# A change to a kernel

A Trainium2 kernel in raw Bass. Each change is traced through the code before it is run; then its result is given, and at the end why.

## The inputs

From the reference program:

~~~python
D_MODEL = 1024
BATCH = 1
SEQ = 128
DEPTH = 2
DEC_BATCH = 1
DEC_SEQ = 512
PAST_LEN = 128
GRID_W = 64
EPS = 1e-6
Q_BLOCK = 128
DA_H = 4
DA_HD = 64
DA_W = DA_H * 2 * DA_HD
ROPE_BASE = 10000.0
SSM_H = 8
SSM_P = 64
SSM_G = 2
SSM_HG = SSM_H // SSM_G
SSM_N = 128
SSM_DI = SSM_H * SSM_P
SSM_CHUNK = 128
CONV_W = 5
CONV_CH = SSM_DI + 2 * SSM_G * SSM_N
NA_H = 8
NA_HD = 64
NA_W = NA_H * NA_HD
WIN_R = 8
WIN_C = 16
QB_C = 16
IN_SIZES = (DA_W, DA_W, DA_W, SSM_DI, CONV_CH, 2 * SSM_H, NA_W, NA_W, NA_W)
IN_W = 3 * DA_W + SSM_DI + CONV_CH + 2 * SSM_H + 3 * NA_W
N_EXPERTS = 32
TOP_K = 4
EXPERT_FF = 128
SHARED_FF = 256
ROUTE_SCALE = 2.5
kernel_name = "hybrid_diffusion_trunk_step"
~~~

The reference program's inputs, by name, type and shape:

~~~text
x_prompt: float32 [1, 128, 1024]
x_sample: float32 [1, 512, 1024]
c: float32 [1, 1024]
cache_da_k: float32 [1, 2, 4, 128, 2, 64]
cache_da_v: float32 [1, 2, 4, 128, 128]
cache_na_k: float32 [1, 2, 8, 128, 64]
cache_na_v: float32 [1, 2, 8, 128, 64]
state_ssm_f: float32 [1, 2, 8, 64, 128]
state_ssm_b: float32 [1, 2, 8, 64, 128]
c_ctx: float32 [1024]
w_ada: float32 [2, 1024, 6144]
b_ada: float32 [2, 6144]
g_pre1: float32 [2, 1024]
g_post1: float32 [2, 1024]
g_pre2: float32 [2, 1024]
g_post2: float32 [2, 1024]
w_in: float32 [2, 1024, 4624]
w_gate: float32 [2, 1024, 3072]
da_lambda: float32 [2, 4, 64]
da_subln: float32 [2, 128]
ssm_conv_w: float32 [2, 5, 1024]
ssm_conv_b: float32 [2, 1024]
ssm_dt_bias: float32 [2, 2, 8]
ssm_a_log: float32 [2, 2, 8]
ssm_d: float32 [2, 8]
ssm_norm: float32 [2, 512]
na_rpb: float32 [2, 8, 15, 31]
w_br_da: float32 [2, 512, 1024]
w_br_ssm: float32 [2, 512, 1024]
w_br_na: float32 [2, 512, 1024]
w_out: float32 [2, 1024, 1024]
w_router: float32 [2, 1024, 32]
b_router: float32 [2, 32]
w_e_gate: float32 [2, 32, 1024, 128]
w_e_up: float32 [2, 32, 1024, 128]
w_e_down: float32 [2, 32, 128, 1024]
w_s_gate: float32 [2, 1024, 256]
w_s_up: float32 [2, 1024, 256]
w_s_down: float32 [2, 256, 1024]
~~~

## The kernel

This version passes the check below. Parts that the changes do not touch are left out, as marked.

~~~python
import math
from contextlib import ExitStack
import concourse.bass as bass
import numpy as np
from concourse import mybir
F32 = mybir.dt.float32
ALU = mybir.AluOpType
ACT = mybir.ActivationFunctionType
AX = mybir.AxisListType
P = 128
D = 1024
KT = D // P
DEPTH = 2
CTX = 128
LAT = 512
TOK = CTX + LAT
TILES = TOK // P
# ... lines 18 to 21 left out
DA_H, DA_HD = 4, 64
NA_H, NA_HD = 8, 64
# ... lines 24 to 27 left out
NBLK = GRID_W // QB_C
# ... lines 29 to 66 left out
def tok(t):
    return slice(t * P, (t + 1) * P)
# ... lines 69 to 106 left out
        self.sem, self.n = sem, 0
# ... lines 108 to 125 left out
def load_section(cx, sp, L, i, first=False):
    kind, which = SECTIONS[L][i]
# ... lines 128 to 160 left out
def project_fm(cx, pe, wide, c, lat, ctx, hT=None, kt_n=KT):
# ... lines 162 to 171 left out
class AdaJob:
    def __init__(self, cx, name, L, which, banks, fold_bank, slot, tmp, row):
        self.cx, self.L, self.which, self.banks, self.fold_bank = cx, L, which, banks, fold_bank
# ... lines 175 to 210 left out
    def taken(self, pe, n):
# ... lines 212 to 214 left out
    def take(self, act, i):
# ... lines 216 to 222 left out
        act.activation(self.tmp[:, i % 2, :], self.cx.ps[:, self.banks[i % len(self.banks)], :], ACT.Copy).then_inc(
# ... lines 224 to 232 left out
    def take_fold(self, act, i):
# ... lines 234 to 239 left out
        act.activation(self.row, self.cx.ps[0:2, self.fold_bank, :], ACT.Copy).then_inc(self.fold_out, 1)
# ... lines 241 to 251 left out
class NoJob:
# ... lines 253 to 258 left out
    def taken(self, pe, n):
# ... lines 260 to 271 left out
        self.bias = tile[:, 128:144].rearrange("p (i k) -> p i k", i=2)
        self.gain = tile[:, 144:152]
        self.sums = tile[:, 152:184].rearrange("p (i g k) -> p i g k", i=2, g=2)
def load_mods(cx, sp, L, sub, mods, done):
    w = cx.w
    for i in range(2):
        section = 3 * sub + i
        sp.dma_start(mods.parts[:, i, :, :], cx.mod_parts[L, 2 * sub + i].rearrange("x (p k) -> p x k", k=KT)).then_inc(
# ... lines 280 to 282 left out
    sp.dma_start(mods.gain, w[("g_pre1", "g_pre2")[sub]][L].rearrange("(p k) -> p k", k=KT)).then_inc(done, 16)
def finish_mods(cx, dve, sub, mods):
    step = cx.vlink
# ... lines 286 to 288 left out
    step(dve, dve.tensor_tensor(cx.mod_shift[:, sub, :, :].rearrange("p k g -> p g k"), mods.sums[:, 0, :, :],
                                spread(mods.bias[:, 0, :], 1, 2), ALU.add))
    step(dve, dve.tensor_tensor(mods.sums[:, 1, :, :], mods.sums[:, 1, :, :], spread(mods.bias[:, 1, :], 1, 2),
                                ALU.add))
    return dve.scalar_tensor_tensor(out=cx.mod_scale[:, sub, :, :].rearrange("p k g -> p g k"),
                                    in0=mods.sums[:, 1, :, :], scalar=1.0, in1=spread(mods.gain, 1, 2),
                                    op0=ALU.add, op1=ALU.mult)
def load_gate(cx, sp, L, sub, gate, bias, gain, done):
    w = cx.w
    section = 3 * sub + 2
    for g in range(2):
        sp.dma_start(gate[:, g, :], cx.gate_rows[L, sub, g:g + 1, :].broadcast_to([P, D])).then_inc(done, 16)
    sp.dma_start(bias, w["b_ada"][L:L + 1, section * D:(section + 1) * D].broadcast_to([P, D])).then_inc(done, 16)
    sp.dma_start(gain, w[("g_post1", "g_post2")[sub]][L:L + 1].broadcast_to([P, D])).then_inc(done, 16)
def finish_gate(cx, dve, gate, bias, gain):
    step = cx.vlink
    step(dve, dve.tensor_tensor(gate[:, :, :], gate[:, :, :], spread(bias, 1, 2), ALU.add))
# ... lines 306 to 310 left out
def stage_first(nc, cx):
    w = cx.w
    L = 0
    with ExitStack() as st:
# ... lines 315 to 322 left out
        sem = cx.sem
        ps = cx.ps
        block = st.enter_context(nc.Block())
        @block.sync
        def _(sp):
# ... lines 328 to 333 left out
            for i in range(2):
                sp.dma_start(mods.bias[:, i, :], w["b_ada"][L, i * D:(i + 1) * D].rearrange(
# ... lines 336 to 340 left out
        def _(pe):
# ... lines 342 to 360 left out
            for k in range(KT):
# ... lines 362 to 364 left out
                for t in range(TILES):
                    out = ps[:, 4 + k % 4, 0:P] if t == 0 else ps[:, k % 4, tok(t - 1)]
                    ins = pe.transpose(out, xn[:, t, k:D:KT], cx.ident)
                ins.then_inc(sem("xnT_ready"), 1)
        @block.scalar
        def _(act):
# ... lines 371 to 379 left out
            act.activation(ms[:, 1, :], ms[:, 0, :], ACT.Sqrt, scale=1.0 / D, bias=cx.eps[:, :]).then_inc(
                sem("rms_ready"), 1)
            for i in range(4):
                act.wait_ge(sem("ada_mm"), i + 1)
                act.activation(tmp[:, i, :], ps[:, i, :], ACT.Copy).then_inc(sem("ada_out"), 1)
            act.wait_ge(sem("mods_known"), 1)
            for k in range(KT):
                act.wait_ge(sem("xnT_ready"), k + 1)
                act.activation(cx.hT[:, k, CTX:TOK], ps[:, k % 4, :], ACT.Identity, scale=cx.mod_scale[:, 0, k, 1:2],
                               bias=cx.mod_shift[:, 0, k, 1:2]).then_inc(sem("h_lat_ready"), 1)
        @block.vector
        def _(dve):
# ... lines 392 to 394 left out
            step(dve, dve.reciprocal(ms[:, 2, :], ms[:, 1, :]))
# ... lines 396 to 401 left out
            dve.tensor_tensor(cx.mod_shift[:, 0, :, :], turned[:, 0, :, :], spread(mods.bias[:, 0, :], 2, 2), ALU.add)
            step(dve, dve.tensor_tensor(cx.mod_scale[:, 0, :, :], turned[:, 1, :, :], spread(mods.bias[:, 1, :], 2, 2),
# ... lines 404 to 412 left out
def conv_tile(t):
    a = 2 if t == 0 else 4 + t * P
    return slice(a, a + P)
def stage_ssm(nc, cx, L):
    w = cx.w
    sem = cx.sem
    LE, GT, GE, LT, ONES = cx.le, cx.gt, cx.ge, cx.lt, cx.ones
    with ExitStack() as st:
# ... lines 421 to 437 left out
        cols = sb("ssm_cols", [P, 52])
        nrm = cols[:, 48:52]
# ... lines 440 to 448 left out
        ps = cx.ps
# ... lines 450 to 485 left out
        def _(pe):
            pe.wait_ge(sem("ssm_conv_in"), 48)
            pe.transpose(ps[:, 7, 0:52], rows[:, :], cx.ident[0:52, 0:52]).then_inc(sem("cols_turned"), 1)
            def xb(m):
# ... lines 490 to 493 left out
                c = slice((m % 4) * P, (m % 4 + 1) * P)
# ... lines 495 to 524 left out
            def turn_xb(t):
# ... lines 526 to 528 left out
                for m in range(4):
                    pe.transpose(ps[:, t % 2, m * P:(m + 1) * P], cv[m][:, conv_tile(t)], cx.ident)
                for m in range(2):
                    ins = pe.transpose(ps[:, 2 + t % 2, m * P:(m + 1) * P], cv[4 + m][:, conv_tile(t)], cx.ident)
                ins.then_inc(sem("xs_turned"), 1)
            def turn_h0(d):
                pe.wait_ge(sem("h0_loaded"), 32)
                for m in range(4):
                    ins = pe.transpose(ps[:, d, m * P:(m + 1) * P], am[:, 4 * d + m, :], cx.ident)
# ... lines 538 to 546 left out
            def turn_final(n):
                pe.wait_ge(sem("ds_used"), n + 1)
                for m in range(4):
                    ins = pe.transpose(ps[:, 2 + n, m * P:(m + 1) * P], tmp[:, m * P:(m + 1) * P], cx.ident)
# ... lines 551 to 565 left out
            for t in range(TILES):
                ins = pe.matmul(ps[:, 6, t * 16:(t + 1) * 16], dts[:, tok(t)], cx.fold[:, 0:16], start=True, stop=True)
# ... lines 568 to 601 left out
            ada.taken(pe, 8)
# ... lines 603 to 665 left out
            for m in range(4):
# ... lines 667 to 669 left out
                for t in range(TILES):
                    out = ps[:, 2 + m % 2, 0:P] if t == 0 else ps[:, m % 2, tok(t - 1)]
                    ins = pe.transpose(out, xs[:, t, m * P:(m + 1) * P], cx.ident)
                ins.then_inc(sem("ossm_turned"), 1)
        @block.scalar
        def _(act):
            def lat_out(m):
# ... lines 677 to 679 left out
                act.activation(xp[:, m % 4, 4 + CTX:4 + TOK], ps[:, m % 2, :], ACT.Copy).then_inc(
# ... lines 681 to 687 left out
            def xs_out(t):
                act.wait_ge(sem("xs_turned"), t + 1)
                act.activation(xs[:, t, :], ps[:, t % 2, :], ACT.Copy).then_inc(sem("xs_out"), 1)
            def gate_lat(m):
                act.wait_ge(sem("gs_lat_mm"), m + 1)
                act.activation(cx.mixT[:, m, CTX:TOK], ps[:, 6, :], ACT.Tanh, scale=0.5).then_inc(sem("gs_lat_out"), 1)
            def gate_ctx(m):
                act.wait_ge(sem("gs_ctx_mm"), m + 1)
                act.activation(cx.mixT[:, m, 0:CTX], ps[:, 7, 0:P], ACT.Tanh, scale=0.5).then_inc(sem("gs_ctx_out"), 1)
# ... lines 697 to 700 left out
            act.activation(dts[:, CTX:TOK], ps[:, 6, :], ACT.Copy)
            act.activation(dts[:, 0:CTX], ps[:, 7, 0:P], ACT.Copy).then_inc(sem("dt_parts_out"), 1)
# ... lines 703 to 715 left out
            act.activation(dv[:, 2], dv[:, 1], ACT.Exp, scale=-1.0)
# ... lines 717 to 747 left out
            def h0_out(d):
                act.wait_ge(sem("h0_turned"), d + 1)
                act.activation(state[d][:, 0 if d == 0 else 3, :], ps[:, d, :], ACT.Copy).then_inc(sem("h0_ready"), 1)
            def hf_out(d):
                act.wait_ge(sem("hf_turned"), d + 1)
                act.activation(mt[:, d, 0:4, :].rearrange("p m n -> p (m n)"), ps[:, 2 + d, :], ACT.Copy).then_inc(
# ... lines 754 to 766 left out
            def squares(t):
                act.wait_ge(sem("y_done"), t + 1)
                if t >= 2:
                    act.wait_ge(sem("y_squares"), 2 * (t - 1))
                for g in range(SSM_G):
                    act.activation(xdd[:, t % 2, g * 256:(g + 1) * 256], xs[:, t, g * 256:(g + 1) * 256],
                                   ACT.Square, accum_out=st2[:, 0, 2 * t + g:2 * t + g + 1]).then_inc(
                        sem("y_squares"), 1)
            for t in range(TILES):
# ... lines 776 to 786 left out
                if t:
                    squares(t - 1)
            gate_lat(7)
            gate_ctx(7)
            squares(TILES - 1)
            act.wait_ge(sem("y_squares"), 2 * TILES)
            act.activation(st2[:, 1, :], st2[:, 0, :], ACT.Sqrt, scale=1.0 / 256, bias=cx.eps[:, :]).then_inc(
                sem("y_rms"), 1)
            for m in range(4):
                act.wait_ge(sem("ossm_turned"), m + 1)
                act.activation(cx.oT[:, m, CTX:TOK], ps[:, m % 2, :], ACT.Copy, scale=nrm[:, m:m + 1]).then_inc(
# ... lines 798 to 834 left out
        def _(dve):
# ... lines 836 to 841 left out
            dve.tensor_copy(cols[:, :], ps[:, 7, 0:52]).then_inc(sem("cols_ready"), 1)
# ... lines 843 to 846 left out
            def conv(m):
# ... lines 848 to 852 left out
                step(dve, dve.tensor_scalar(o, xp[:, m % 4, 0:n], cols[:, m:m + 1], cols[:, 40 + m:41 + m],
                                            ALU.mult, ALU.add))
                for j in range(1, CONV_W):
                    ins = dve.scalar_tensor_tensor(out=o, in0=xp[:, m % 4, j:j + n], scalar=cols[:, 8 * j + m:8 * j + m + 1], in1=o,
# ... lines 857 to 875 left out
            step(dve, dve.reciprocal(dv[:, 6], dv[:, 5]))
# ... lines 877 to 939 left out
            step(dve, dve.reciprocal(st2[:, 2, :], st2[:, 1, :]))
# ... lines 941 to 945 left out
            for m in range(4):
                dve.wait_ge(sem("ossm_turned"), m + 1)
                dve.tensor_scalar(cx.oT[:, m, 0:CTX], ps[:, 2 + m % 2, 0:P], nrm[:, m:m + 1], None, ALU.mult).then_inc(
                    sem("ossm_ctx"), 1)
def stage_mix_s(nc, cx, L):
    sem = cx.sem
    ps = cx.ps
    with ExitStack() as st:
# ... lines 954 to 958 left out
        def _(pe):
            wide = section_ready(cx, pe, ("br", "s")).rearrange("p (k n) -> p k n", k=4)
            for m in range(KT):
# ... lines 962 to 964 left out
                project_fm(cx, pe, wide, slice(m * P, (m + 1) * P), ps[:, b, :], ps[:, b + 1, 0:P], cx.oT, 4).then_inc(
# ... lines 966 to 980 left out
def stage_mix(nc, cx, L, n, branch, g0):
    sem = cx.sem
    ps = cx.ps
# ... lines 984 to 986 left out
    first, second = slice(0, HALF), slice(HALF, TOK)
    with ExitStack() as st:
# ... lines 989 to 993 left out
        S = sb("mix_S", [P, 2, 4, KH, P])
# ... lines 995 to 1003 left out
        def weights(eng, q):
            wide = section_ready(cx, eng, ("gate", g0 + q // 2)).rearrange("p (k n) -> p k n", k=KT)
            a = slice((q % 2) * 2 * P, (q % 2) * 2 * P + P)
            b = slice((q % 2) * 2 * P + P, (q % 2) * 2 * P + 2 * P)
# ... lines 1008 to 1025 left out
        def _(pe):
# ... lines 1027 to 1056 left out
            def branches(q):
# ... lines 1058 to 1060 left out
                for c in range(2):
                    for x, half in enumerate((first, second)):
                        for k in range(4):
                            ins = pe.matmul(ps[:, BR + 2 * c + x, 0:HALF], wb[:, k, (2 * q + c) * P:(2 * q + c + 1) * P],
                                            cx.oT[:, k, half], start=(k == 0), stop=(k == 3))
# ... lines 1066 to 1076 left out
        def _(act):
            for q in range(PAIRS):
                b = q % 2
                act.wait_ge(name("c11"), q + 1)
                act.activation(gate[:, b, 0, first], gate[:, b, 0, first], ACT.Tanh, scale=0.5)
                act.wait_ge(name("c22"), q + 1)
                act.activation(gate[:, b, 1, second], gate[:, b, 1, second], ACT.Tanh, scale=0.5)
                act.wait_ge(name("c21"), q + 1)
                act.activation(gate[:, b, 1, first], gate[:, b, 1, first], ACT.Tanh, scale=0.5)
                act.wait_ge(name("c12"), q + 1)
                act.activation(gate[:, b, 0, second], gate[:, b, 0, second], ACT.Tanh, scale=0.5).then_inc(
# ... lines 1088 to 1127 left out
                    dve.tensor_tensor(cx.mixT[:, 2 * q + c, :], cx.mixT[:, 2 * q + c, :], prod[:, c, :],
                                      ALU.add).then_inc(name("gated"), 1)
            gates(0)
            for q in range(1, PAIRS):
                merge(q - 1)
                gates(q)
            merge(PAIRS - 1)
def stage_da(nc, cx, L):
    w = cx.w
# ... lines 1137 to 1143 stand in the diff
        qT = sb("da_qT", [P, DA_H, TOK])
        kT = sb("da_kT", [P, DA_H, KW])
        v = sb("da_v", [P, TILES + 1, 512])
        stage = sb("da_stage", [P, DA_H, P])
        rope = sb("da_rope", [P, 2, LAT])
        rt = sb("da_rt", [P, 2, LAT])
        e = sb("da_e", [P, 2, 2, PAST + LAT])
        aT = sb("da_aT", [P, 5, P])
        o = sb("da_o", [P, TILES, 512])
        sub = sb("da_sub", [P, P])
        lam = sb("da_lam", [P, 4, DA_HD])
# ... lines 1155 to 1160 left out
        ss = sb("da_ss", [P, 3, 20])
# ... lines 1162 to 1168 left out
        def _(sp):
            sp.dma_start(stage[:, :, :], w["cache_da_k"].rearrange("o l h n t d -> (o l) h n (t d)")[
                bass.ds(L, 1)].rearrange("o h n d -> n (o h) d")).then_inc(sem("da_cache_k"), 16)
            sp.dma_start(v[:, 1, :].rearrange("p (h d) -> p h d", h=DA_H),
# ... lines 1173 to 1175 left out
            sp.dma_start(sub[:, :], w["da_subln"][bass.ds(L, 1)].broadcast_to([P, P])).then_inc(sem("da_small"), 16)
            sp.dma_start(lam[:, :, :].rearrange("p a b -> p (a b)"),
                         w["da_lambda"].rearrange("l a b -> l (a b)")[bass.ds(L, 1)].broadcast_to(
                             [P, 4 * DA_HD])).then_inc(sem("da_small"), 16)
# ... lines 1180 to 1186 left out
            sp.dma_start(cx.new_da_v.rearrange("o l h n d -> (o l) h n d")[bass.ds(L, 1)].rearrange(
                "o h n d -> n (o h) d"), v[:, 0, :].rearrange("p (h d) -> p h d", h=DA_H)).then_inc(
# ... lines 1189 to 1193 left out
        def _(pe):
            for n in range(8):
# ... lines 1196 to 1200 left out
                c = slice(m * P, (m + 1) * P)
# ... lines 1202 to 1213 left out
            ada.taken(pe, 8)
# ... lines 1215 to 1235 left out
            for h in range(DA_H):
                ins = pe.transpose(ps[:, 0, h * P:(h + 1) * P], stage[:, h, :], cx.ident)
            ins.then_inc(sem("da_kc_turned"), 1)
            for h in range(DA_H):
                ins = pe.transpose(ps[:, 1, h * P:(h + 1) * P], kT[:, h, 0:CTX], cx.ident)
# ... lines 1241 to 1245 left out
            def scores(u):
                t, h = units[u]
                if u:
                    pe.wait_ge(sem("da_exp"), 2 * u - 1)
                q = [qT[64 * m:64 * m + 64, h, tok(t)] for m in range(2)]
# ... lines 1251 to 1262 left out
            def turn(u):
                pe.wait_ge(sem("da_a_ready"), u + 1)
                keys = 1 if units[u][0] == 0 else 5
                for c in range(1, keys):
                    pe.transpose(ps[:, 6, (c - 1) * P:c * P], e[:, u % 2, 0, c * P:(c + 1) * P], cx.ident)
                if u:
                    pe.wait_ge(sem("da_o_out"), u)
                pe.transpose(ps[:, 7, 0:P], e[:, u % 2, 0, 0:P], cx.ident).then_inc(sem("da_turned"), 1)
            def values(u):
                t, h = units[u]
# ... lines 1273 to 1275 left out
                    ins = pe.matmul(ps[:, 7, 256:384], aT[:, c, :], v[:, c + (t > 0), h * P:(h + 1) * P],
                                    start=(c == 0), stop=(c == keys - 1))
                ins.then_inc(sem("da_o_mm"), 1)
            pe.wait_ge(sem("da_cache_v"), 16)
            scores(0)
            for u in range(len(units)):
                if u + 1 < len(units):
                    scores(u + 1)
                if u:
# ... lines 1285 to 1299 stand in the diff
            for n in range(8):
                act.wait_ge(sem("da_mm"), n + 1)
                dst = qT if n < 4 else kT
                act.activation(dst[:, n % 4, -LAT:], ps[:, n % 2, :], ACT.Copy,
                               scale=DA_HD ** -0.5 if n < 4 else 1.0).then_inc(sem("da_lat_out"), 1)
                if n == 7:
                    ada.take_fold(act, 6)
                ada.take(act, n)
            ada.take_fold(act, 7)
# ... lines 1309 to 1312 left out
            for t in range(TILES):
                act.wait_ge(sem("da_v_mm"), t + 1)
                act.activation(v[:, t if t == 0 else t + 1, :], ps[:, 6 + t % 2, :], ACT.Copy).then_inc(
                    sem("da_v_out"), 1)
            act.wait_ge(sem("da_kc_turned"), 2)
            act.activation(kT[:, :, CTX:CTX + PAST], ps[:, 0, :].rearrange("p (h n) -> p h n", h=DA_H),
                           ACT.Copy).then_inc(sem("da_kc_out"), 1)
            def evacuate(u):
# ... lines 1321 to 1323 left out
                if units[u][0]:
                    act.activation(aT[:, 1:5, :].rearrange("p c q -> p (c q)"), ps[:, 6, :], ACT.Copy)
                act.activation(aT[:, 0, :], ps[:, 7, 0:P], ACT.Copy).then_inc(sem("da_aT_out"), 1)
            def exps(u, m):
                t = units[u][0]
                n = 2 * u + m
                if u >= 2:
                    act.wait_ge(sem("da_turned"), u - 1)
                act.wait_ge(sem("da_max"), n + 1)
                b = s_banks(n)
                if t == 0:
                    src, dst = ps[:, b, 0:CTX], e[:, u % 2, m, 0:CTX]
                else:
                    src = ps[:, b:b + 2, 0:320]
# ... lines 1338 to 1349 stand in the diff
            exps(0, 0)
            exps(0, 1)
# ... lines 1352 to 1369 stand in the diff
            def rope_chunk(n):
                x = (qT if n < 4 else kT)[:, n % 4, -LAT:]
                dve.wait_ge(sem("da_rot"), n + 1)
                r = rt[:, n % 2, :]
                dve.tensor_tensor(r, ps[:, 4 + n % 2, :], rope[:, 1, :], ALU.mult).then_inc(sem("da_sin"), 1)
                step(dve, dve.tensor_tensor(x, x, rope[:, 0, :], ALU.mult))
                dve.tensor_tensor(x, x, r, ALU.add).then_inc(sem("da_roped"), 1)
            dve.wait_ge(sem("da_small"), 64)
            step(dve, dve.tensor_tensor(lam[:, 0:4:2, :], lam[:, 0:4:2, :], lam[:, 1:4:2, :], ALU.mult))
            dve.tensor_reduce(ls[:, 0:2], lam[:, 0:4:2, :], AX.X, ALU.add).then_inc(sem("da_lam_sums"), 1)
            for n in range(8):
                dve.wait_ge(sem("da_mm"), n + 1)
                dve.tensor_scalar((qT if n < 4 else kT)[:, n % 4, 0:CTX], ps[:, 2 + n % 2, 0:P],
                                  DA_HD ** -0.5 if n < 4 else 1.0, None, ALU.mult).then_inc(sem("da_ctx_out"), 1)
# ... lines 1384 to 1390 left out
            step(dve, dve.tensor_scalar(sub[:, :], sub[:, :], lk[:, 1:2], None, ALU.mult))
# ... lines 1392 to 1394 left out
            def maxima(u, m):
                n = 2 * u + m
                dve.wait_ge(sem("da_scores"), n + 1)
                b = s_banks(n)
                if n >= 4:
                    dve.wait_ge(sem("da_exp"), n - 3)
                src = ps[:, b, 0:CTX] if units[u][0] == 0 else ps[:, b:b + 2, 0:320]
                dve.tensor_reduce(nmx[:, u % 2, m:m + 1], src, AX.X if units[u][0] == 0 else AX.XY, ALU.max,
                                  negate=True).then_inc(sem("da_max"), 1)
# ... lines 1404 to 1409 stand in the diff
                                            ALU.mult, ALU.mult))
                dve.scalar_tensor_tensor(out=e0, in0=e1, scalar=co[:, u % 2:u % 2 + 1], in1=e0, op0=ALU.mult,
                                         op1=ALU.add).then_inc(sem("da_a_ready"), 1)
            def take(u):
                t, h = units[u]
# ... lines 1415 to 1442 stand in the diff
    ps = cx.ps
    KW = TOK + PAST
    ALLK = NKEY + PAST
    units = [(b, h) for b in range(1 + NBLK) for h in range(NA_H)]
    with ExitStack() as st:
        def sb(name, shape):
            return st.enter_context(nc.sbuf_tensor(f"{name}_{L}", shape, F32))
        qT = sb("na_qT", [P, 4, TOK])
# ... lines 1451 to 1456 left out
        bias = sb("na_bias", [P, 2, ALLK])
# ... lines 1458 to 1474 left out
        def _(sp):
            def load_raw(n):
                b, h = units[NA_H + n]
# ... lines 1478 to 1490 left out
            for t in range(1, TILES):
                sp.wait_ge(sem("na_v_out"), t + 1)
                sp.dma_start(cx.v_scratch[tok(t - 1), :], vlo[:, t - 1, :]).then_inc(sem("na_v_dumped"), 16)
# ... lines 1494 to 1511 left out
        def _(pe):
# ... lines 1513 to 1519 left out
            for n in range(8):
# ... lines 1521 to 1525 left out
                c = slice(m * P, (m + 1) * P)
# ... lines 1527 to 1537 left out
            for c in range(4):
                ins = pe.transpose(ps[:, 0, c * P:(c + 1) * P],
                                   stage[:, 2 * c:2 * c + 2, :].rearrange("p h d -> p (h d)"), cx.ident)
            ins.then_inc(sem("na_kc_turned"), 1)
            for c in range(4):
                ins = pe.transpose(ps[:, 1, c * P:(c + 1) * P], kT[:, c, 0:CTX], cx.ident)
# ... lines 1544 to 1548 left out
            def scores(g):
                b, h = units[2 * g]
                if g >= 2:
                    if units[2 * g - 4][0] == 0:
# ... lines 1553 to 1556 left out
                q = [qT[64 * x:64 * x + 64, c, tok(b)] for x in range(2)]
# ... lines 1558 to 1571 left out
            def turn(u):
# ... lines 1573 to 1575 left out
                for c in range(1 if units[u][0] == 0 else 3):
                    ins = pe.transpose(ps[:, 4 + u % 2, c * P:(c + 1) * P], pr[:, u % 2, c * P:(c + 1) * P], cx.ident)
                ins.then_inc(sem("na_turned"), 1)
            def values(u):
                b, h = units[u]
# ... lines 1581 to 1584 left out
                c = slice(h * 64, (h + 1) * 64)
# ... lines 1586 to 1594 left out
            def output(b):
# ... lines 1596 to 1598 left out
                for c in range(4):
                    ins = pe.transpose(ps[:, 7, c * P:(c + 1) * P], o[:, b % 2, c * P:(c + 1) * P], cx.ident)
                ins.then_inc(sem("ona_turned"), 1)
            ada.taken(pe, 4)
            ada.folded(pe, 2)
            scores(0)
            for u in range(len(units)):
                if u % 2 == 0 and u + 2 < len(units):
# ... lines 1607 to 1612 left out
            values(len(units) - 1)
            output(NBLK)
        @block.scalar
        def _(act):
            ada.load(act, 0)
            for t in range(TILES):
                act.wait_ge(sem("na_v_mm"), t + 1)
                dst = v0[:, 0, :] if t == 0 else vlo[:, t - 1, :]
                act.activation(dst, ps[:, 6 + t % 2, :], ACT.Copy).then_inc(sem("na_v_out"), 1)
            for n in range(8):
                act.wait_ge(sem("na_mm"), n + 1)
                if n < 4:
                    act.activation(reverse(qT[:, n, CTX:TOK].rearrange("p (j r c) -> p r j c", j=NBLK, r=ROWS), 1, 3),
                                   ps[:, n % 2, :].rearrange("p (r j c) -> p r j c", j=NBLK, r=ROWS), ACT.Copy,
                                   scale=NA_HD ** -0.5).then_inc(sem("na_lat_out"), 1)
                else:
                    act.activation(kT[:, n - 4, -LAT:], ps[:, n % 2, :], ACT.Copy).then_inc(sem("na_lat_out"), 1)
# ... lines 1630 to 1635 left out
            act.activation(kT[:, :, CTX:CTX + PAST], ps[:, 0, :].rearrange("p (h n) -> p h n", h=4),
                           ACT.Copy).then_inc(sem("na_kc_out"), 1)
            def evacuate(u):
# ... lines 1639 to 1641 left out
                c = 1 if units[u][0] == 0 else 3
                act.activation(pT[:, u % 2, 0:c, :].rearrange("p c q -> p (c q)"), ps[:, 4 + u % 2, 0:c * P],
                               ACT.Copy).then_inc(sem("na_pT_out"), 1)
            for u, (b, h) in enumerate(units):
# ... lines 1646 to 1648 left out
                if b == 0:
                    act.activation(pr[:, u % 2, 0:CTX], ps[:, u % 4, 0:CTX], ACT.Exp, bias=nmx[:, u % 4:u % 4 + 1],
                                   accum_out=sm[:, b % 2, h:h + 1]).then_inc(sem("na_exp"), 1)
                else:
                    if h == 0 and b >= 2:
                        act.wait_ge(sem("na_o_out"), b - 1)
                    act.activation(pr[:, u % 2, :], pr[:, u % 2, :], ACT.Exp, bias=nmx[:, u % 4:u % 4 + 1],
# ... lines 1656 to 1658 left out
            evacuate(len(units) - 1)
        @block.vector
        def _(dve):
            step = cx.vlink
            for x in range(2):
                ins = dve.memset(bias[:, x, NKEY:ALLK], 0.0)
# ... lines 1665 to 1673 left out
            def maxima(u):
                b, h = units[u]
                dve.wait_ge(sem("na_scores"), u + 1)
                if u >= 4:
                    dve.wait_ge(sem("na_exp"), u - 3)
                if b == 0:
                    dve.tensor_reduce(nmx[:, u % 4:u % 4 + 1], ps[:, u % 4, 0:CTX], AX.X, ALU.max,
                                      negate=True).then_inc(sem("na_max"), 1)
                    return
                n = u - NA_H
                dve.wait_ge(sem(f"na_raw{n % 4}"), 16 * (n // 4 + 1))
                dve.tensor_tensor(bias[:, u % 2, 0:NKEY], raw[:, n % 4, :], mask[:, b - 1, :], ALU.add).then_inc(
                    sem("na_bias_ready"), 1)
                dve.wait_ge(sem("na_bias_ready"), n + 1)
                if u >= 2:
                    dve.wait_ge(sem("na_turned"), u - 1)
                dve.tensor_tensor_reduce(out=pr[:, u % 2, :], in0=ps[:, u % 4, 0:ALLK], in1=bias[:, u % 2, :],
                                         scale=1.0, scalar=-3.0e38, op0=ALU.add, op1=ALU.max,
                                         accum_out=mx[:, u % 4:u % 4 + 1]).then_inc(sem("na_s_read"), 1)
                dve.wait_ge(sem("na_s_read"), n + 1)
                dve.tensor_scalar(nmx[:, u % 4:u % 4 + 1], mx[:, u % 4:u % 4 + 1], -1.0, None, ALU.mult).then_inc(
                    sem("na_max"), 1)
            def take(b):
                step(dve, dve.reciprocal(rc[:, b % 2, :], sm[:, b % 2, :]))
# ... lines 1698 to 1704 left out
            def spill(b):
                dve.wait_ge(sem("ona_turned"), b + 1)
                src = ps[:, 7, :].rearrange("p (c q) -> p c q", c=4)
                for c in range(4):
                    if b == 0:
                        dst, s = cx.oT[:, c, 0:CTX], src[:, c, :]
                    else:
                        dst = grid(cx.oT[:, c, CTX:TOK])[:, :, QB_C * (b - 1):QB_C * b]
# ... lines 1713 to 1715 left out
            for u, (b, h) in enumerate(units):
                maxima(u)
# ... lines 1718 to 1723 left out
            dve.wait_ge(sem("na_o_mm"), len(units))
            dve.wait_ge(sem("na_exp"), len(units))
# ... lines 1726 to 1729 left out
def stage_tail(nc, cx, L, m, x):
    w = cx.w
    sem = cx.sem
    ps = cx.ps
    with ExitStack() as st:
# ... lines 1735 to 1790 left out
        def _(sp):
# ... lines 1792 to 1802 left out
            for t in range(TILES):
                sp.wait_ge(sem("rows_low_out"), t + 1)
                sp.wait_ge(sem("rows_high_out"), t + 1)
                sp.dma_start(cx.h_rows[tok(t), :], xn[:, t, :]).then_inc(sem("rows_stored"), 16)
# ... lines 1807 to 1871 left out
        def _(pe):
            wide = [section_ready(cx, pe, ("out", n)).rearrange("p (k n) -> p k n", k=KT) for n in range(2)]
            def out_tile(t):
                if t >= 2:
                    pe.wait_ge(sem("mixed_out"), t - 1)
                for n in range(2):
                    for k in range(KT):
                        ins = pe.matmul(ps[:, 2 * (t % 2) + n, :], cx.mixT[:, k, tok(t)], wide[n][:, k, :],
                                        start=(k == 0), stop=(k == KT - 1))
                ins.then_inc(sem("mixed_mm"), 1)
            def turn_norm(t):
# ... lines 1883 to 1886 left out
                for k in range(KT):
                    ins = pe.transpose(ps[:, 4 + k // 4, (k % 4) * P:(k % 4 + 1) * P], xn[:, t, k:D:KT], cx.ident)
                ins.then_inc(sem("n2_turned"), 1)
            def router(t):
# ... lines 1891 to 1894 left out
                for k in range(KT):
                    ins = pe.matmul(ps[:, 7, t * NE:(t + 1) * NE], cx.hT[:, k, tok(t)], wr[:, k, :], start=(k == 0),
                                    stop=(k == KT - 1))
                ins.then_inc(sem("router_mm"), 1)
            def rows_low(t):
# ... lines 1900 to 1902 left out
                for k in range(4):
                    ins = pe.transpose(ps[:, 6, k * P:(k + 1) * P], cx.hT[:, k, tok(t)], cx.ident)
                ins.then_inc(sem("rows_low_turned"), 1)
            def rows_high(t):
                pe.wait_ge(sem("h_high"), t + 1)
                pe.wait_ge(sem("rows_low_out"), t + 1)
                for k in range(4):
                    ins = pe.transpose(ps[:, 6, k * P:(k + 1) * P], cx.hT[:, 4 + k, tok(t)], cx.ident)
# ... lines 1911 to 1931 left out
            def shared(c, up):
                a = up * SFF + c * P
                b = 4 * c
                return project_fm(cx, pe, sh, slice(a, a + P), ps[:, b + up, :], ps[:, b + 2, up * P:(up + 1) * P])
# ... lines 1936 to 1950 left out
            for j in range(2):
                ins = pe.transpose(ps[0:1, 7, j * P:(j + 1) * P], ids[:, j:j + 1], cx.ident)
# ... lines 1953 to 1964 left out
            def turn(n, i=0):
# ... lines 1966 to 1970 left out
                for k in range(KT):
                    ins = pe.transpose(ps[:, k // 4, (k % 4) * P:(k % 4 + 1) * P], xg[:, b, k * P:(k + 1) * P],
                                       cx.ident)
                ins.then_inc(sem("x_turned"), 1)
            def up(n, i, s):
# ... lines 1976 to 1978 left out
                for k in range(KT):
                    for c in range(LANES):
                        rows = slice(c * GRAIN, (c + 1) * GRAIN)
# ... lines 1982 to 1985 left out
            def turn_hidden(n, i):
                b = n % 2
                pe.wait_ge(sem("tile_hid"), at(n + 1, i))
                pe.transpose(ps[:, 2 + b, 2 * P:3 * P], hid[:, b, :], cx.ident).then_inc(sem("hid_turned"), 1)
            def down(n, i, s):
# ... lines 1991 to 1994 left out
                for h in range(2):
                    for c in range(LANES):
                        rows = slice(c * GRAIN, (c + 1) * GRAIN)
# ... lines 1998 to 2019 left out
        def _(act):
            def rows_low(t):
                act.wait_ge(sem("rows_low_turned"), t + 1)
                act.activation(xn[:, t, 0:SEC], ps[:, 6, :], ACT.Copy).then_inc(sem("rows_low_out"), 1)
            def modulate(t):
# ... lines 2025 to 2027 left out
                for k in range(4):
                    g = min(t, 1)
                    ins = act.activation(cx.hT[:, k, tok(t)], ps[:, 4, k * P:(k + 1) * P], ACT.Identity,
                                         scale=cx.mod_scale[:, 1, k, g:g + 1], bias=cx.mod_shift[:, 1, k, g:g + 1])
                ins.then_inc(sem("h_low"), 1)
            for t in range(TILES):
# ... lines 2034 to 2040 left out
                act.activation(ms[:, 1, t:t + 1], ms[:, 0, t:t + 1], ACT.Sqrt, scale=1.0 / D,
                               bias=cx.eps4[:, :]).then_inc(sem("mixed_rms"), 1)
# ... lines 2043 to 2050 left out
                act.activation(ms[:, 4, t:t + 1], ms[:, 3, t:t + 1], ACT.Sqrt, scale=1.0 / D,
                               bias=cx.eps[:, :]).then_inc(sem("n2_rms"), 1)
# ... lines 2053 to 2064 left out
            def turned(n, i=0):
# ... lines 2066 to 2068 left out
                act.activation(xT[:, n % 2, 0:4, :].rearrange("p k s -> p (k s)"), ps[:, 0, :], ACT.Copy).then_inc(
# ... lines 2070 to 2074 left out
            def hidden_out(n, i):
                b = n % 2
                act.wait_ge(sem("hid_turned"), at(n + 1, i))
                act.activation(hidT[:, b, :], ps[:, 2 + b, 2 * P:3 * P], ACT.Copy).then_inc(sem("hidT_out"), 1)
# ... lines 2079 to 2086 left out
            with act.Fori(0, count) as i:
                for n in range(UNROLL):
# ... lines 2089 to 2094 left out
                    act.activation(y[:, b, 0:SEC], ps[:, 4 + 2 * b, :], ACT.Copy).then_inc(sem("y_low"), 1)
        @block.vector
        def _(dve):
            step = cx.vlink
            def modulate(t):
                g = min(t, 1)
                dve.wait_ge(sem("n2_turned"), t + 1)
                for k in range(4, KT):
                    ins = dve.tensor_scalar(cx.hT[:, k, tok(t)], ps[:, 5, (k - 4) * P:(k - 3) * P],
# ... lines 2104 to 2115 left out
            for t in range(TILES):
                b = 2 * (t % 2)
                dve.wait_ge(sem("mixed_rms"), t + 1)
                step(dve, dve.reciprocal(ms[:, 2, t:t + 1], ms[:, 1, t:t + 1]))
# ... lines 2120 to 2128 left out
                step(dve, dve.reciprocal(ms[:, 5, t:t + 1], ms[:, 4, t:t + 1]))
# ... lines 2130 to 2160 left out
            step(dve, dve.reciprocal(small[:, 3, :], small[:, 2, :]))
# ... lines 2162 to 2264 left out
def stage_combine(nc, cx, L, m, x):
    sem = cx.sem
    ps = cx.ps
    BUFS = 8
    more = L + 1 < DEPTH
    with ExitStack() as st:
# ... lines 2271 to 2283 left out
        def _(pe):
            def turn_norm(t):
# ... lines 2286 to 2288 left out
                for k in range(KT):
                    ins = pe.transpose(ps[:, 6 + k // 4, (k % 4) * P:(k % 4 + 1) * P], xn[:, t, k:D:KT], cx.ident)
# ... lines 2291 to 2310 left out
        def _(act):
            def norm(t):
                act.wait_ge(sem("x2_ready"), t + 1)
                act.activation(junk[:, t, :], x[:, t, :], ACT.Square, accum_out=fs[:, 3, t:t + 1]).then_inc(
                    sem("n1_sq"), 1)
                act.wait_ge(sem("n1_sq"), t + 1)
                act.activation(fs[:, 4, t:t + 1], fs[:, 3, t:t + 1], ACT.Sqrt, scale=1.0 / D,
                               bias=cx.eps[:, :]).then_inc(sem("n1_rms"), 1)
                act.wait_ge(sem("n1_rstd"), t + 1)
                act.activation(xn[:, t, :], x[:, t, :], ACT.Copy, scale=fs[:, 5, t:t + 1]).then_inc(sem("n1_ready"), 1)
                act.wait_ge(sem("n1_turned"), t + 1)
                g = min(t, 1)
                for k in range(KT):
                    ins = act.activation(cx.hT[:, k, tok(t)], ps[:, 6 + k // 4, (k % 4) * P:(k % 4 + 1) * P],
                                         ACT.Identity, scale=cx.mod_scale[:, 0, k, g:g + 1],
                                         bias=cx.mod_shift[:, 0, k, g:g + 1])
                ins.then_inc(sem("n1_mod"), 1)
            for t in range(TILES):
# ... lines 2329 to 2332 left out
                act.activation(fs[:, 1, t:t + 1], fs[:, 0, t:t + 1], ACT.Sqrt, scale=1.0 / D,
                               bias=cx.eps[:, :]).then_inc(sem("co_rms"), 1)
# ... lines 2335 to 2359 left out
        def _(dve):
# ... lines 2361 to 2376 left out
            def norm(t):
                dve.wait_ge(sem("n1_rms"), t + 1)
                dve.reciprocal(fs[:, 5, t:t + 1], fs[:, 4, t:t + 1]).then_inc(sem("n1_rstd"), 1)
# ... lines 2380 to 2409 left out
    cx = Cx()
    cx.layer = 0
    cx.w = w
    (cx.y_prompt, cx.y_sample, cx.new_da_k, cx.new_da_v, cx.new_na_k, cx.new_na_v, cx.new_ssm_f,
     cx.new_ssm_b) = outs
    cx.v_scratch = nc.dram_tensor("v_scratch", [LAT, 512], F32, kind="Internal").ap()
    cx.h_rows = nc.dram_tensor("h_rows", [TOK, D], F32, kind="Internal").ap()
    cx.y_rows = nc.dram_tensor("y_rows", [TOP_K * TOK + 4, D], F32, kind="Internal").ap()
    cx.gate_rows = nc.dram_tensor("gate_rows", [DEPTH, 2, 2, D], F32, kind="Internal").ap()
    cx.mod_parts = nc.dram_tensor("mod_parts", [DEPTH, 4, 8, D], F32, kind="Internal").ap()
    cx.rpb_scratch = nc.dram_tensor("rpb_scratch", [DEPTH * NA_H, RPB_ROW], F32, kind="Internal").ap()
# ... lines 2421 to 2424 left out
        cx.fold = sb("fold", [P, 32])
        cx.eps = sb("eps", [P, 1])
        cx.eps4 = sb("eps4", [P, 1])
        cx.ring = sb("ring", [P, SLOTS, 4096])
        cx.hT = sb("hT", [P, KT, TOK])
        cx.mod_scale = sb("mod_scale", [P, 2, KT, 2])
        cx.mod_shift = sb("mod_shift", [P, 2, KT, 2])
        cx.csT = sb("csT", [P, KT, 32])
        cx.ps = st.enter_context(nc.psum_tensor("ps", [P, 8, 512], F32))
        cx.ident, cx.rot, cx.le, cx.gt, cx.ge, cx.lt, cx.ones = (base[:, n * P:(n + 1) * P] for n in range(7))
        half_sems = {}
        def sem(name):
            if name not in half_sems:
                half_sems[name] = cx.half.enter_context(nc.semaphore(f"{name}_{cx.layer}"))
            return half_sems[name]
        cx.lay = []
# ... lines 2441 to 2452 left out
        cx.sem = sem
# ... lines 2454 to 2534 left out
~~~

## The check

Each version is built for the chip and then run in the instruction-level simulator with its race detector on. The run must end, and the outputs must be finite and agree with the reference within bounds. A version can fail by a data race, a semaphore race, a deadlock, NaN or inf, wrong values, a read of memory that it has not written, or a refusal by the build. The simulator fills memory that was never written with NaN and refuses most reads of bytes that still belong to an earlier tile. The race detector takes semaphore waits and drains, with what follows from them, as order. Queue order serves between TensorE's matmuls and transposes, except in the row-tile case below; on another engine it does not order a compute instruction's write after an earlier compute instruction's read, whatever the distance. It also counts as data races, when nothing orders them, two engines on one PSUM bank and 32-partition quadrant, reads included; two matmuls from different row tiles of one tiling mode into one bank and quadrant; and two Pool instructions in which different Q7 cores both read or both write the same 16 partitions, the cores being counted from each operand's start partition. A wait on an engine's compute instruction covers its earlier compute instructions. Most reads of SBUF or PSUM bytes last written under another tensor's name are refused, padding included.

## Change 1, to the kernel above

~~~diff
--- before.py
+++ after.py
@@ -1137,7 +1137,10 @@
     sem = cx.sem
     ps = cx.ps
     KW = TOK + PAST
-    units = [(t, h) for t in range(TILES) for h in range(DA_H)]
+    units = []
+    for t in range(1, TILES):
+        units += [(t, 0), (t, 1), (0, t - 1), (t, 2), (t, 3)]
+    UPT = DA_H + 1
     with ExitStack() as st:
         def sb(name, shape):
             return st.enter_context(nc.sbuf_tensor(f"{name}_{L}", shape, F32))
@@ -1285,15 +1288,16 @@
                     values(u - 1)
                 turn(u)
             values(len(units) - 1)
+            def turn_out(h, t):
+                out = ps[:, 4 + h // 2, (h % 2) * P:(h % 2 + 1) * P] if t == 0 else ps[:, h, tok(t - 1)]
+                return pe.transpose(out, o[:, t, h * P:(h + 1) * P], cx.ident)
             pe.wait_ge(sem("da_normed"), 1)
             for h in range(DA_H):
-                if h >= 2:
-                    pe.wait_ge(sem("oda_lat"), h - 1)
-                    pe.wait_ge(sem("oda_ctx"), h - 1)
-                for t in range(TILES):
-                    out = ps[:, 2 + h % 2, 0:P] if t == 0 else ps[:, h % 2, tok(t - 1)]
-                    ins = pe.transpose(out, o[:, t, h * P:(h + 1) * P], cx.ident)
-                ins.then_inc(sem("oda_turned"), 1)
+                for t in range(TILES - 1):
+                    turn_out(h, t)
+            pe.wait_ge(sem("da_normed"), 2)
+            for h in range(DA_H):
+                turn_out(h, TILES - 1).then_inc(sem("oda_turned"), 1)
         @block.scalar
         def _(act):
             ada.load(act, 0)
@@ -1338,12 +1342,12 @@
                     dst = e[:, u % 2, m, :].rearrange("p (x k) -> p x k", x=2)
                 act.activation(dst, src, ACT.Exp, bias=nmx[:, u % 2, m:m + 1],
                                accum_out=sm[:, u % 2, m:m + 1]).then_inc(sem("da_exp"), 1)
-            def squares(t):
-                act.wait_ge(sem("da_o_out"), (t + 1) * DA_H)
-                if t == 0:
+            def squares(t, n, taken):
+                act.wait_ge(sem("da_o_out"), taken)
+                if n == 0:
                     act.wait_ge(sem("da_roped"), 8)
                 else:
-                    act.wait_ge(sem("da_squares"), t * DA_H)
+                    act.wait_ge(sem("da_squares"), n * DA_H)
                 for h in range(DA_H):
                     act.activation(rt[:, 0, h * P:(h + 1) * P], o[:, t, h * P:(h + 1) * P], ACT.Square,
                                    accum_out=ss[:, 0, t * DA_H + h:t * DA_H + h + 1]).then_inc(sem("da_squares"), 1)
@@ -1352,18 +1356,22 @@
             for u in range(len(units)):
                 if u + 1 < len(units):
                     exps(u + 1, 0)
+                    exps(u + 1, 1)
+                else:
+                    squares(0, TILES - 2, UPT * (TILES - 2) + 3)
                 evacuate(u)
-                if u + 1 < len(units):
-                    exps(u + 1, 1)
-                if u % DA_H == 1 and u > DA_H:
-                    squares(u // DA_H - 1)
-            squares(TILES - 1)
-            act.wait_ge(sem("da_squares"), 20)
-            act.activation(ss[:, 1, :], ss[:, 0, :], ACT.Sqrt, scale=1.0 / (2 * DA_HD), bias=cx.eps[:, :]).then_inc(
-                sem("da_rms"), 1)
+                if u % UPT == 1 and u > UPT:
+                    squares(u // UPT, u // UPT - 1, UPT * (u // UPT))
+            act.wait_ge(sem("da_squares"), DA_H * (TILES - 1))
+            act.activation(ss[:, 1, 0:DA_H * (TILES - 1)], ss[:, 0, 0:DA_H * (TILES - 1)], ACT.Sqrt,
+                           scale=1.0 / (2 * DA_HD), bias=cx.eps[:, :]).then_inc(sem("da_rms"), 1)
+            squares(TILES - 1, TILES - 1, len(units))
+            act.wait_ge(sem("da_squares"), DA_H * TILES)
+            act.activation(ss[:, 1, DA_H * (TILES - 1):DA_H * TILES], ss[:, 0, DA_H * (TILES - 1):DA_H * TILES],
+                           ACT.Sqrt, scale=1.0 / (2 * DA_HD), bias=cx.eps[:, :]).then_inc(sem("da_rms"), 1)
             for h in range(DA_H):
                 act.wait_ge(sem("oda_turned"), h + 1)
-                act.activation(cx.oT[:, h, CTX:TOK], ps[:, h % 2, :], ACT.Copy).then_inc(sem("oda_lat"), 1)
+                act.activation(cx.oT[:, h, CTX:TOK], ps[:, h, :], ACT.Copy).then_inc(sem("oda_lat"), 1)
         @block.vector
         def _(dve):
             step = cx.vlink
@@ -1404,6 +1412,8 @@
             def combine(u):
                 keys = CTX if units[u][0] == 0 else PAST + LAT
                 dve.wait_ge(sem("da_exp"), 2 * u + 2)
+                if u >= 2:
+                    dve.wait_ge(sem("da_o_out"), u - 1)
                 step(dve, dve.reciprocal(rc[:, u % 2, :], sm[:, u % 2, :]))
                 e0, e1 = e[:, u % 2, 0, 0:keys], e[:, u % 2, 1, 0:keys]
                 step(dve, dve.tensor_scalar(co[:, u % 2:u % 2 + 1], sm[:, u % 2, 0:1], rc[:, u % 2, 1:2], ls[:, 5:6],
@@ -1415,28 +1425,31 @@
                 dve.wait_ge(sem("da_o_mm"), u + 1)
                 dve.tensor_scalar(o[:, t, h * P:(h + 1) * P], ps[:, 7, 256:384], rc[:, u % 2, 0:1], None,
                                   ALU.mult).then_inc(sem("da_o_out"), 1)
+            def norm(tiles, n):
+                cols = slice(DA_H * tiles[0], DA_H * (tiles[-1] + 1))
+                dve.wait_ge(sem("da_rms"), n)
+                step(dve, dve.reciprocal(ss[:, 2, cols], ss[:, 1, cols]))
+                for t in tiles:
+                    for h in range(DA_H):
+                        x = o[:, t, h * P:(h + 1) * P]
+                        ins = dve.scalar_tensor_tensor(out=x, in0=x, scalar=ss[:, 2, t * 4 + h:t * 4 + h + 1],
+                                                       in1=sub[:, :], op0=ALU.mult, op1=ALU.mult)
+                ins.then_inc(sem("da_normed"), 1)
             maxima(0, 0)
             maxima(0, 1)
             for u in range(len(units)):
                 if u + 1 < len(units):
                     maxima(u + 1, 0)
+                    maxima(u + 1, 1)
                 combine(u)
                 if u:
                     take(u - 1)
-                if u + 1 < len(units):
-                    maxima(u + 1, 1)
             take(len(units) - 1)
-            dve.wait_ge(sem("da_rms"), 1)
-            step(dve, dve.reciprocal(ss[:, 2, :], ss[:, 1, :]))
-            for t in range(TILES):
-                for h in range(DA_H):
-                    x = o[:, t, h * P:(h + 1) * P]
-                    ins = dve.scalar_tensor_tensor(out=x, in0=x, scalar=ss[:, 2, t * 4 + h:t * 4 + h + 1],
-                                                   in1=sub[:, :], op0=ALU.mult, op1=ALU.mult)
-            ins.then_inc(sem("da_normed"), 1)
+            norm(range(TILES - 1), 1)
+            norm(range(TILES - 1, TILES), 2)
             for h in range(DA_H):
                 dve.wait_ge(sem("oda_turned"), h + 1)
-                dve.tensor_copy(cx.oT[:, h, 0:CTX], ps[:, 2 + h % 2, 0:P]).then_inc(sem("oda_ctx"), 1)
+                dve.tensor_copy(cx.oT[:, h, 0:CTX], ps[:, 4 + h // 2, (h % 2) * P:(h % 2 + 1) * P]).then_inc(sem("oda_ctx"), 1)
 def stage_na(nc, cx, L):
     w = cx.w
     sem = cx.sem
~~~

### Trace

1. The diff, hunk by hunk.
 - `units` is reordered to (t,0),(t,1),(0,t-1),(t,2),(t,3) for t=1..4, with `UPT = 5`.
 - PE tail: transposes go to banks 0-3 and 4-5 in two phases; waits on `oda_lat` and `oda_ctx` leave, and `da_normed` is waited at 1 and 2.
 - ACT `squares(t, n, taken)`: new thresholds on `da_o_out` and `da_squares`, with `rt` and `ss` touched.
 - ACT loop: both `exps(u + 1, ·)` come before `evacuate(u)`; Sqrt is split into columns 0:16 and 16:20; the output copy reads bank h.
 - DVE `combine`: adds a wait `da_o_out >= u - 1`.
 - DVE loop: both maxima come before combine; `norm` is split; the context copy reads banks 4 and 5.

2. Units. The count is 4*5 = 20, the same as 5*4. Tile t's last unit has index 5t-1; tile 0's units are 2, 7, 12 and 17 with h=0..3. All 20 pairs appear once.

3. Score banks. The body of `s_banks` is left out. `scores(u)` waits `da_exp >= 2u-1`, and the sources are `ps[:, b:b + 2, 0:320]`, with banks 6 and 7 used by `turn`. Three pairs rotating over n fit these waits: n=2u+1 reuses the pair of n=2u-2, whose exp brings the count to 2u-1. Neither `scores` nor `maxima` changes its threshold, and the exps still complete in n order. A context unit uses only the first bank of its pair, so mixing kinds adds no overlap. The row tiles for m=0 and m=1 use separate pairs, and reuse of a pair is ordered through exp.

4. Does anything fail when unit 0 is a latent unit? `scores(0)` now reads roped `qT` and the cached and roped part of `kT`, and writes both banks of each pair. The PE waits just before `scores` (lines 1241-1245) are left out, so this start cannot be closed from print. In the old order bank 0 already had to be free of the `da_kc_out` read at that point. For `turn(0)`, bank 6 is now written at once: `da_a_ready` 1 follows `da_exp` 2, which follows the ACT copies of `v` from banks 6 and 7. `values(0)` reads v[:,1..5]; slot 1 is covered by `da_cache_v` 16, the others by the earlier ACT copies.

5. Moving `exps(u+1,1)` ahead of `evacuate(u)`. Buffer e[:, (u+1)%2] was last read by `turn(u-1)`. `exps(u+1)` waits `da_turned >= u`, which is exactly that turn. For u+1=2, it is turned 1; for u+1=19, turned 18. `sm` was last read by `combine(u-1)`, which precedes `da_a_ready` u and so `turn(u-1)`. `nmx` slot: maxima n waits `da_exp >= n-3`, past exp n-4 that read it. These hold at n=4 (1) and n=39 (36).

6. What did the old position supply? Formerly exp(u,1) followed `evacuate(u-1)`, thus `turn(u-1)`, thus `da_o_out` u-1; so `combine(u)` could overwrite `rc[:, u % 2]` after `take(u-2)` read it. That chain is gone. The new line `dve.wait_ge(sem("da_o_out"), u - 1)` demands the increment of `take(u-2)`: at u=2 the value is 1, at u=19 it is 18. `co` is protected by a different chain: da_exp 2u+2, turned u-1, a_ready u-1.

7. Cycle search, trip u=6. DVE: maxima(7,0) and maxima(7,1) need `da_scores` 16 from PE `scores(7)`, which needs `da_exp` 13, exps(6,0), issued in ACT trip 5. ACT exps(7,·) need `da_turned` 6, `turn(5)`, which needs `da_a_ready` 6 and `da_o_out` 5, both from DVE trip 5 or earlier. `combine(6)` needs exp 14 from ACT trip 5. `take(5)` needs `values(5)`, fed by `evacuate(5)`. Nothing points forward.

8. Bank 7 with the shared readers: `turn(u)` waits `da_o_out` u before its transpose there, so `take(u-1)` has finished before `evacuate(u)` reads. Bank 6 in `turn(u)` comes after `values(u-1)` on PE; the wait of `values` on `evacuate` is in left-out lines 1273-1275 and is not altered.

9. Squares. u=6 calls squares(1,0,5), waiting five takes, tile 1 complete. u=11: squares(2,1,10). u=16: squares(3,2,15). At u=19: squares(0,3,18), waiting da_squares 12; unit 17 is take number 18. Is that a deadlock before `evacuate(19)`? `take(17)` is in DVE trip 18 and needs `values(17)`, fed by `evacuate(17)`; combine(18) before it needs exp 38 from ACT trip 17. It completes. The first call waits `da_roped` 8 before using `rt`; later calls wait for all prior squares.

10. Sqrt: `da_squares` 16 is four tiles 1,2,3,0, exactly columns 0:16. Then squares(4,4,20) waits 16 and `da_o_out` 20, and the second Sqrt waits 20. `da_rms` rises 1, 2 in ACT order. DVE `norm(range(4),1)` takes slice 0:16; `norm(range(4,5),2)` takes 16:20. ACT writes ss[:,1,16:20] while DVE reads 0:16: disjoint. The o tiles 0-3 are overwritten only after their squares, via rms 1; tile 4 via rms 2.

11. PE tail. After `da_normed` 1, PE writes banks 0-3 columns 0:384 and banks 4, 5. Are the last exps and maxima still reading there? `da_normed` 1 follows `da_rms` 1, behind exps(19,1) and evacuate(19) on ACT, and follows DVE's maxima. So they are done. Phase 2 writes ps[:, h, 384:512] after normed 2, with `oda_turned` h+1 per head. The transposes clear has_written bits, not earlier data, by the Trainium skill's PSUM page, so columns 0:384 survive.

12. Removed waits on `oda_lat` and `oda_ctx`: they guarded bank reuse by parity. Now each head has its own bank 0-3, and banks 4 and 5 are fully written in phase 1. ACT reads bank h after PE's last write to it; PE goes on to bank h+1. DVE reads bank 4 (h=0,1) or 5 (h=2,3), never ACT's bank, and PE no longer writes them. Context columns (h%2)*128 match the writes. Counts of `oda_lat` and `oda_ctx` still end at 4.

13. Legality: slices of 16 and 4 columns, fp32 Copy out of PSUM by ACT and DVE, SBUF destinations. No allocation grows.

14. Weighing. Every printed dependence closes. The riskiest new access is combine's overwrite of `rc` without the old exp-after-evacuate chain, closed by the `da_o_out` u-1 wait. The remaining uncertainty is the unprinted waits before `scores(0)`. A pass is the likely result.

Verdict before the run: it passes the check (chance of passing: 78 in 100).

### Result

The version passed the check. It also gave the right result on a Trainium2 chip.

## Why change 1 passed

A near version failed with a data race:

~~~text
RaceCondition: Single-core race (core 0)
WRITE(da_rc_0) without proper synchronization with prior op READ(da_rc_0) which is DVE instruction #338, but this WRITE is only synchronized with DVE instructions through #336.
Prior Instruction I-3291 : DVE TensorScalarPtr wait:S[da_o_mm_0]>=18 out=[dt.float32@da_o_0_set+384:[[2560, 128], [1, 128]]] in=[dt.float32@ps_set+3840:[[4096, 128], [1, 128]], dt.float32@da_rc_0_set+2:[[4, 128], [1, 1]]] op0=AluOpType.mult reverse0=False op1=AluOpType.bypass reverse1=False apply_transpose=False is_tensor_scalar_addr=False is_scalar_tensor_tensor=False is_tensor_tensor_scan=False negate_second_output=False  update:S[da_o_out_0]++1
[cut]
~~~

From that version to this one:

~~~diff
--- before.py
+++ after.py
@@ -1358,8 +1358,9 @@
                     exps(u + 1, 0)
                     exps(u + 1, 1)
+                else:
+                    squares(0, TILES - 2, UPT * (TILES - 2) + 3)
                 evacuate(u)
                 if u % UPT == 1 and u > UPT:
                     squares(u // UPT, u // UPT - 1, UPT * (u // UPT))
-            squares(0, TILES - 2, UPT * (TILES - 2) + 3)
             act.wait_ge(sem("da_squares"), DA_H * (TILES - 1))
             act.activation(ss[:, 1, 0:DA_H * (TILES - 1)], ss[:, 0, 0:DA_H * (TILES - 1)], ACT.Sqrt,
@@ -1412,4 +1413,6 @@
                 keys = CTX if units[u][0] == 0 else PAST + LAT
                 dve.wait_ge(sem("da_exp"), 2 * u + 2)
+                if u >= 2:
+                    dve.wait_ge(sem("da_o_out"), u - 1)
                 step(dve, dve.reciprocal(rc[:, u % 2, :], sm[:, u % 2, :]))
                 e0, e1 = e[:, u % 2, 0, 0:keys], e[:, u % 2, 1, 0:keys]
~~~

The weakest place is `rc[:, u % 2, :]`. `combine(u)` overwrites the slot that `take(u-2)` reads, both on DVE. By the rule of the check, DVE queue order does not order a write after an earlier read, so semaphores must.

In the kernel before the change, `exps(u + 1, 1)` stood after `evacuate(u)`. So `da_exp` at 2u+2 implied `turn(u-1)`, whose `pe.wait_ge(sem("da_o_out"), u)` form demanded u-1, the increment of `take(u-2)`. With both exps ahead of `evacuate`, exps(u) proves only `da_turned` u-1, hence `turn(u-2)` and `da_o_out` u-2: `take(u-3)`. That route leaves one take uncovered. For u < 19 another route still covers it: `maxima(u + 1, 0)` stands before `combine(u)` on DVE and waits for `scores(u + 1)`, which PE issues after `turn(u-1)` and so after its wait for `da_o_out` u-1. At u=19 there is no `maxima(u + 1, ...)`, so only `combine(19)` is left without an order. The new line `dve.wait_ge(sem("da_o_out"), u - 1)` closes it.

The near version lacked that wait. Its message names a DVE read of `da_rc_0` after `da_o_mm_0` >= 18, output `da_o_0` at +384: `take(17)`, unit (0,3), slot 1. The message as cut does not show the writer, but the only printed write of `rc` is the reciprocal in `combine`, and the only one to slot 1 after `take(17)` is that of `combine(19)`. This version waits for 18 there, exactly that take. The moved `squares(0, ...)` call gives DVE no such order; it needs the 18th take, `take(17)`, which does not depend on `evacuate(19)`, so it does not deadlock.

The trace in hindsight. The forecast was right. Step 6 decided it: it names the lost chain through `evacuate` and the wait that replaces it, with 1 at u=2 and 18 at u=19, both correct. It does not say that `da_scores`, waited for in `maxima(u + 1, 0)`, still gives the same order for every u below 19, so the new wait is needed only at u=19. Step 9 correctly clears the moved `squares` call: 18 takes, `da_squares` 12, no need of `evacuate(19)`. Step 3 inferred the `s_banks` rotation from the wait thresholds, step 4 left the waits before `scores(0)` open, and step 8 leaned on an unprinted wait in `values`. The passing check settles these three doubts for the simulator; the correct chip result is separate evidence for that run.

To carry over. When exps move ahead of an evacuation in a software pipeline, recompute which take the exp semaphore still implies for each two-slot scalar buffer, and do so separately for the last trip, where the waits of the look-ahead drop out. A DVE overwrite after an earlier DVE read needs a semaphore chain covering that very read, or an explicit drain or draining barrier between the two.
